# A change to a kernel

A Trainium2 kernel in Tile for eight cores. Each change is traced through the code before it is run; then its result is given, and at the end why.

## The inputs

From the reference program:

~~~python
D_MODEL = 1024
BATCH = 1
SEQ = 1024
DEPTH = 1
GRID_W = 64
CTX_LEN = 256
DA_HEADS = 4
DA_HEAD_DIM = 64
DA_V_DIM = 2 * DA_HEAD_DIM
DA_WIDTH = DA_HEADS * DA_V_DIM
HG_HEADS = 4
HG_HEAD_DIM = 128
HG_WIDTH = HG_HEADS * HG_HEAD_DIM
MIX_WIDTH = DA_WIDTH + HG_WIDTH
IN_WIDTH = 3 * DA_WIDTH + 5 * HG_WIDTH
SPLITS = (DA_WIDTH, 2 * DA_WIDTH, 3 * DA_WIDTH, 3 * DA_WIDTH + HG_WIDTH,
          3 * DA_WIDTH + 2 * HG_WIDTH, 3 * DA_WIDTH + 3 * HG_WIDTH, 3 * DA_WIDTH + 4 * HG_WIDTH)
CTX_KV_END = 3 * DA_WIDTH + 3 * HG_WIDTH
CTX_SPLITS = (DA_WIDTH, 2 * DA_WIDTH, 2 * DA_WIDTH + HG_WIDTH, 2 * DA_WIDTH + 2 * HG_WIDTH)
CHUNK = 64
Q_BLOCK = 128
N_EXPERTS = 16
CAPACITY_FACTOR = 2
EXPERT_FF = 1024
ROPE_THETA = 10000.0
NORM_EPS = 1e-6
kernel_name = "hybrid_diffattn_hgrn2_ecmoe_dit_layer"
_drawn_inputs = setup_float32
def setup_float32(seed: int = 0) -> dict:
    key = jax.random.key(0)
    ks = jax.random.split(key, 24)
    D = D_MODEL
    def nrm(k, shape, scale):
        return jax.random.normal(k, shape, jnp.float32) * scale
    return {
        "x": nrm(ks[0], (BATCH, SEQ, D), 1.0),
        "c": nrm(ks[1], (BATCH, D), 1.0),
        "ctx": nrm(ks[2], (BATCH, CTX_LEN, D), 1.0),
        "c_ctx": nrm(ks[3], (D,), 1.0),
        "w_ada": nrm(ks[4], (DEPTH, D, 6 * D), 0.5 * D ** -0.5),
        "b_ada": nrm(ks[5], (DEPTH, 6 * D), 0.02),
        "norm_pre_mix": 1.0 + nrm(ks[6], (DEPTH, D), 0.05),
        "norm_post_mix": 1.0 + nrm(ks[7], (DEPTH, D), 0.05),
        "norm_pre_ffn": 1.0 + nrm(ks[8], (DEPTH, D), 0.05),
        "norm_post_ffn": 1.0 + nrm(ks[9], (DEPTH, D), 0.05),
        "w_in": nrm(ks[10], (DEPTH, D, IN_WIDTH), D ** -0.5),
        "da_lambda_q1": nrm(ks[11], (DEPTH, DA_HEAD_DIM), 0.1),
        "da_lambda_k1": nrm(ks[12], (DEPTH, DA_HEAD_DIM), 0.1),
        "da_lambda_q2": nrm(ks[13], (DEPTH, DA_HEAD_DIM), 0.1),
        "da_lambda_k2": nrm(ks[14], (DEPTH, DA_HEAD_DIM), 0.1),
        "da_subln": 1.0 + nrm(ks[15], (DEPTH, DA_V_DIM), 0.05),
        "hg_lower_bound": nrm(ks[16], (DEPTH + 1, 2, HG_WIDTH), 0.5),
        "hg_norm": 1.0 + nrm(ks[17], (DEPTH, HG_HEAD_DIM), 0.05),
        "w_out": nrm(ks[18], (DEPTH, MIX_WIDTH, D), MIX_WIDTH ** -0.5),
        "w_router": nrm(ks[19], (DEPTH, D, N_EXPERTS), D ** -0.5),
        "w_gate": nrm(ks[20], (DEPTH, N_EXPERTS, D, EXPERT_FF), D ** -0.5),
        "w_up": nrm(ks[21], (DEPTH, N_EXPERTS, D, EXPERT_FF), D ** -0.5),
        "w_down": nrm(ks[22], (DEPTH, N_EXPERTS, EXPERT_FF, D), EXPERT_FF ** -0.5),
    }
def setup_float32(seed=0):
    import zlib
    import numpy as np
    out = dict(_drawn_inputs(seed))
    spreads = {}
    factors = {'norm_post_ffn': 3.816,
     'da_lambda_k1': 2.731,
     'da_lambda_q2': 3.598,
     'da_lambda_k2': 4.412,
     'da_subln': 2.896}
    for name, (base, spread) in spreads.items():
        noise = np.random.default_rng([zlib.crc32(name.encode()), seed]).standard_normal(out[name].shape)
        drawn = base * np.exp(spread * noise) if base else spread * noise
        out[name] = jnp.asarray(drawn.astype(out[name].dtype))
    for name, factor in factors.items():
        out[name] = (out[name] * factor).astype(out[name].dtype)
    return out
def setup_inputs():
    return {k: jnp.asarray(v).astype(jnp.bfloat16) for k, v in setup_float32(0).items()}
~~~

## The kernel

This version passes the check below. Parts that the changes do not touch are left out, as marked.

~~~python
import numpy as np
import ml_dtypes
from concourse import mybir
import concourse.bass as bass
from concourse.kernels.custom_comms.mesh import (
    tile_mesh_allgather_device,
    tile_mesh_alltoall_device,
)
dt = mybir.dt
Alu = mybir.AluOpType
AF = mybir.ActivationFunctionType
AX = mybir.AxisListType
F16, F32, BF = dt.float16, dt.float32, dt.bfloat16
RG = [list(range(8))]
EPS = 1e-6
def input_shard_spec():
    a = ("core_a", "core_b", "hbm")
    return {
        "w_gate": (None, a, None, None),
        "w_up": (None, a, None, None),
        "w_down": (None, a, None, None),
    }
def _tables():
# ... lines 24 to 40 left out
    mask = np.tile(mask, (1, 4))
    tri = (s <= r).astype(np.float64)
    iot = np.tile(np.arange(128)[None], (128, 1))
    c16 = np.concatenate([ident, perm, tri, iot], 1).astype(np.float16)
    return rope, jm, mask, c16, ident.astype(np.float32), ident.astype(ml_dtypes.bfloat16)
def kernel(tc, ins, outs):
    nc = tc.nc
    V, A, G, T = nc.vector, nc.scalar, nc.gpsimd, nc.tensor
    pid = nc.partition_id()
    hd = pid // 2
    dr = pid % 2
# ... lines 52 to 54 left out
    mask_d = nc.inline_tensor(mask_np, name="mask_c")
    c16_d = nc.inline_tensor(c16_np, name="c16_c")
    id32_d = nc.inline_tensor(id32_np, name="id32_c")
    idb_d = nc.inline_tensor(idb_np, name="idb_c")
    from contextlib import ExitStack
    with ExitStack() as st:
        P = st.enter_context(tc.sbuf_pool(name="persist", bufs=1))
        W = st.enter_context(tc.sbuf_pool(name="wts", bufs=1))
        PS = st.enter_context(tc.psum_pool(name="ps", bufs=2))
        def big(name, dtype=F32):
            n = 1536 if dtype == F32 else 3072
            return PS.tile([128, n], dtype, name=name, tag="big")
        def small(name, dtype=F32):
            n = 512 if dtype == F32 else 1024
            return PS.tile([128, n], dtype, name=name, tag="s")
        def rsqrt(out, ss, scale, tmp):
            A.activation(tmp, ss, AF.Ln, bias=eps[:, 0:1], scale=scale)
            A.activation(out, tmp, AF.Exp, scale=-0.5)
        c16 = P.tile([128, 512], F16, name="c16")
        id32 = P.tile([128, 128], F32, name="id32")
        idb = P.tile([128, 128], BF, name="idb")
        jd = P.tile([128, 128], F16, name="jd")
        eps = P.tile([128, 1], F32, name="eps")
        ones16 = P.tile([128, 128], BF, name="ones16")
        rows = P.tile([42, 128], BF, name="rows")
        cols = P.tile([128, 42], F32, name="cols")
        ident, perm, tri, iot = (c16[:, i * 128 : (i + 1) * 128] for i in range(4))
        V.memset(eps[:], EPS)
        V.memset(ones16[:], 1.0)
        phA = ExitStack()
        A0 = phA.enter_context(tc.sbuf_pool(name="pA", bufs=1))
        phX = ExitStack()
        X0 = phX.enter_context(tc.sbuf_pool(name="pX", bufs=1))
        cin = X0.tile([128, 8, 2], BF, name="cin")
        nc.sync.dma_start(out=cin[:, :, 0], in_=ins["c"][0].rearrange("(p k) -> p k", k=8))
        nc.sync.dma_start(out=cin[:, :, 1], in_=ins["c_ctx"].rearrange("(p k) -> p k", k=8))
        for i, n in enumerate(("norm_pre_mix", "norm_post_mix", "norm_pre_ffn", "norm_post_ffn")):
            nc.scalar.dma_start(out=rows[8 * i : 8 * i + 8, :], in_=ins[n][0].rearrange("(k c) -> k c", c=128))
# ... lines 93 to 102 left out
        wa = X0.tile([128, 6, 8, 128], BF, name="wa")
# ... lines 104 to 108 left out
        xr = X0.tile([128, 8, 1024], F16, name="xr")
        xrc = X0.tile([128, 2, 1024], F16, name="xrc")
        xro = X0.tile([128, 1024], F16, name="xro")
        xown = P.tile([128, 1024], BF, name="xown")
        ssx = P.tile([128, 11], F32, name="ssx")
        rx = P.tile([128, 11], F32, name="rx")
        rt = P.tile([128, 11], F32, name="rt")
        junk = P.tile([128, 1024], BF, name="junk")
        def prep(src, idx, dst, x=None):
            if x is None:
                x = X0.tile([128, 1024], BF, name="xin", tag="xin", bufs=4)
            nc.sync.dma_start(out=x[:], in_=src)
            if idx % 2 == 0:
                A.activation(junk[:], x[:], AF.Square, accum_out=ssx[:, idx : idx + 1])
            else:
                j2 = X0.tile([128, 1024], BF, name="junk2", tag="junk2", bufs=1)
                V.tensor_tensor_reduce(
                    out=j2[:], in0=x[:], in1=x[:], scale=1.0, scalar=0.0, op0=Alu.mult, op1=Alu.add,
                    accum_out=ssx[:, idx : idx + 1],
                )
            rsqrt(rx[:, idx : idx + 1], ssx[:, idx : idx + 1], 1.0 / 1024, rt[:, idx : idx + 1])
            V.tensor_scalar(out=dst, in0=x[:], scalar1=rx[:, idx : idx + 1], scalar2=None, op0=Alu.mult)
        for j in range(2):
            prep(ins["ctx"][0, bass.ds(dr * (128 - 256 * j) + 128 * j, 128), :], 8 + j, xrc[:, j])
        for j in range(8):
            prep(ins["x"][0, bass.ds(dr * (896 - 256 * j) + 128 * j, 128), :], j, xr[:, j])
        wv = ins["w_in"][0].rearrange("(k p) x -> p k x", p=128)
        win = {}
        for n, off in (("f", dr * 512 + (hd * 128 + 1536)), ("k", hd * 128 + 512), ("q", hd * 128), ("hq", hd * 128 + 3072)):
            win[n] = A0.tile([128, 8, 128], BF, name="w_" + n)
            nc.sync.dma_start(out=win[n][:], in_=wv[:, :, bass.ds(off, 128)])
        wvi = A0.tile([128, 8, 256], BF, name="wvi")
        nc.sync.dma_start(out=wvi[:, :, 0:128], in_=wv[:, :, bass.ds(hd * 128 + 1024, 128)])
        nc.sync.dma_start(out=wvi[:, :, 128:256], in_=wv[:, :, bass.ds(hd * 128 + 2560, 128)])
        rope = A0.tile([128, 2, 1024], F16, name="rope")
        nc.scalar.dma_start(out=rope[:], in_=rope_d.rearrange("d p c t -> p d c t")[:, bass.ds(dr, 1)].rearrange("p d c t -> p (d c) t"))
        cosT, sinT = rope[:, 0], rope[:, 1]
        msk = A0.tile([128, 512], dt.uint16, name="msk")
        nc.scalar.dma_start(out=msk[:], in_=mask_d[:, :])
        nc.scalar.dma_start(out=id32[:], in_=id32_d[:, :])
        for m in (2, 3, 4, 5):
            nc.sync.dma_start(out=wa[:, m], in_=wav[:, :, bass.ds(pid * 128 + m * 1024, 128)])
        prep(ins["x"][0, bass.ds(pid * 128, 128), :], 10, xro[:], x=xown)
        wg_in = A0.tile([128, 8, 512], BF, name="wg_in")
        nc.sync.dma_start(out=wg_in[:], in_=wv[:, :, 3584:4096])
        lamr = A0.tile([128, 4, 64], BF, name="lamr")
        for i, n in enumerate(("da_lambda_q1", "da_lambda_k1", "da_lambda_q2", "da_lambda_k2")):
            nc.scalar.dma_start(out=lamr[:, i, :], in_=ins[n][0:1, :].to_broadcast([128, 64]))
        pc = small("pc", BF)
        T.transpose(pc[:, 0:42], rows[:, :], idb[0:42, 0:42])
        V.tensor_copy(out=cols[:], in_=pc[:, 0:42])
        csg = X0.tile([128, 16], F32, name="csg")
        cs16 = X0.tile([128, 8, 2], F16, name="cs16")
        def sigmoid_chain(dst, src, scale=-1.0):
            A.activation(dst, src, AF.Exp, scale=scale)
            V.tensor_scalar(out=dst, in0=dst, scalar1=1e18, scalar2=None, op0=Alu.min)
            A.activation(dst, dst, AF.Ln, bias=1.0)
            A.activation(dst, dst, AF.Exp, scale=-1.0)
        sigmoid_chain(csg[:], cin[:].rearrange("p k c -> p (k c)"))
        V.tensor_tensor(out=cs16[:].rearrange("p k c -> p (k c)"), in0=csg[:], in1=cin[:].rearrange("p k c -> p (k c)"), op=Alu.mult)
        modA = P.tile([128, 4], F32, name="modA")
        modB = P.tile([128, 4], F32, name="modB")
        modAall = P.tile([128, 8, 4], F32, name="modAall")
        modBall = P.tile([128, 8, 4], F32, name="modBall")
# ... lines 173 to 178 left out
        gs1 = P.tile([128, 2, 8], F32, name="gs1")
        sh1 = P.tile([128, 2, 8], F32, name="sh1")
# ... lines 181 to 184 left out
        hT = A0.tile([128, 8, 1280], F16, name="hT")
# ... lines 186 to 208 left out
        hTo = P.tile([128, 8, 128], F16, name="hTo")
# ... lines 210 to 218 left out
        for m in range(2, 6):
            for k in range(8):
                T.matmul(pm2[:, 2 * m : 2 * m + 2], lhsT=wa[:, m, k, :], rhs=cs16[:, k, :], start=(k == 0), stop=(k == 7))
            V.tensor_scalar(out=modB[:, m - 2 : m - 1], in0=pm2[:, 2 * m : 2 * m + 1], scalar1=cols[:, 32 + m : 33 + m], scalar2=None, op0=Alu.add)
        tile_mesh_allgather_device(tc, modBall[:], modB[:], "R p f -> S p R f", replica_groups=RG)
        phX.close()
        SEG = ((0, 512), (512, 512), (1024, 256))
        H0 = phA.enter_context(tc.sbuf_pool(name="pH", bufs=1))
        def proj(w, name, lo, n):
            ps = big(name)
            for k in range(8):
                o = 0
                while o < n:
                    w_ = min(512, n - o)
                    T.matmul(ps[:, o : o + w_], lhsT=w[:, k, :], rhs=hT[:, k, lo + o : lo + o + w_], start=(k == 0), stop=(k == 7))
                    o += w_
            return ps
        zps = proj(win["f"], "zps", 0, 1280)
        e = H0.tile([128, 1280], F32, name="e")
        sigmoid_chain(e[:], zps[:, 0:1280])
        lbc = P.tile([128, 3], F32, name="lbc")
        V.tensor_tensor(out=lbc[:, 0:1], in0=cols[:, 41:42], in1=cols[:, 40:41], op=Alu.subtract)
        A.activation(lbc[:, 0:1], lbc[:, 0:1], AF.Exp)
        V.tensor_scalar(out=lbc[:, 0:1], in0=lbc[:, 0:1], scalar1=1e18, scalar2=1.0, op0=Alu.min, op1=Alu.add)
        V.reciprocal(out=lbc[:, 0:1], in_=lbc[:, 0:1])
        V.tensor_scalar(out=lbc[:, 1:2], in0=lbc[:, 0:1], scalar1=-1.0, scalar2=1.0, op0=Alu.mult, op1=Alu.add)
        V.tensor_scalar(out=lbc[:, 2:3], in0=lbc[:, 0:1], scalar1=1.0, scalar2=-1.0, op0=Alu.mult, op1=Alu.add)
        lf = H0.tile([128, 1280], F32, name="lf")
        A.activation(lf[:], e[:], AF.Ln, bias=lbc[:, 0:1], scale=lbc[:, 1:2])
        kk = H0.tile([128, 1280], F16, name="kk")
        V.tensor_scalar(out=kk[:], in0=e[:], scalar1=lbc[:, 2:3], scalar2=lbc[:, 1:2], op0=Alu.mult, op1=Alu.add)
        V.tensor_scalar(out=lf[:], in0=lf[:], scalar1=-5.4, scalar2=None, op0=Alu.max)
        zero = P.tile([128, 1], F32, name="zero")
        V.memset(zero[:], 0.0)
        B = H0.tile([128, 1280], F32, name="B")
        V.tensor_tensor_scan(out=B[:], data0=lf[:], data1=zero[:, 0:1].to_broadcast([128, 1280]), initial=0.0, op0=Alu.add, op1=Alu.add)
        kps = proj(win["k"], "kps", 0, 1280)
        kT = H0.tile([128, 1280], F16, name="kT")
        kraw = H0.tile([128, 1024], F16, name="kraw")
# ... lines 258 to 263 left out
        qraw = H0.tile([128, 512], F16, name="qraw")
        A.activation(qraw[:], qps[:, 0:512], AF.Copy)
        def rope_apply(dst, raw, cs, sn, shp):
            pr = small("pr")
            T.matmul(pr[:], lhsT=perm, rhs=raw, start=True, stop=True)
            t1 = H0.tile([128, 512], F16, name="rt1", tag="rt1", bufs=2)
            t2 = H0.tile([128, 512], F16, name="rt2", tag="rt2", bufs=2)
            v = (lambda a: a.rearrange("p (j t) -> p j t", t=64)) if shp else (lambda a: a)
            V.tensor_tensor(out=v(t1[:]), in0=v(pr[:]), in1=sn, op=Alu.mult)
            V.tensor_tensor(out=v(t2[:]), in0=v(raw), in1=cs, op=Alu.mult)
            V.tensor_tensor(out=dst, in0=t1[:], in1=t2[:], op=Alu.add)
        qT = H0.tile([128, 512], F16, name="qT")
# ... lines 276 to 280 left out
        vi = H0.tile([128, 10, 256], F16, name="vi")
        for g5 in range(2):
            pv = big("pv")
            for i in range(5):
                for k in range(8):
                    tt = g5 * 5 + i
                    T.matmul(pv[:, i * 256 : i * 256 + 256], lhsT=hT[:, k, tt * 128 : tt * 128 + 128], rhs=wvi[:, k, :], start=(k == 0), stop=(k == 7))
            A.activation(vi[:, g5 * 5 : g5 * 5 + 5, :].rearrange("p a b -> p (a b)"), pv[:, 0:1280], AF.Copy)
        hqps = proj(win["hq"], "hqps", 256, 1024)
        hq = H0.tile([128, 1024], F16, name="hq")
        A.activation(hq[:], hqps[:, 0:1024], AF.Copy)
        lam = P.tile([128, 4], F32, name="lam")
        lt = P.tile([128, 2, 64], F32, name="lt")
        V.tensor_tensor(out=lt[:], in0=lamr[:, 0:4:2, :], in1=lamr[:, 1:4:2, :], op=Alu.mult)
        V.tensor_reduce(out=lam[:, 0:2], in_=lt[:], axis=AX.X, op=Alu.add)
        A.activation(lam[:, 0:2], lam[:, 0:2], AF.Exp)
        V.tensor_tensor(out=lam[:, 2:3], in0=lam[:, 1:2], in1=lam[:, 0:1], op=Alu.subtract)
        V.tensor_scalar(out=lam[:, 2:3], in0=lam[:, 2:3], scalar1=-0.2, scalar2=None, op0=Alu.add)
        sub8 = P.tile([128, 1], F32, name="sub8")
        V.tensor_scalar(out=sub8[:], in0=cols[:, 38:39], scalar1=0.8, scalar2=None, op0=Alu.mult)
        sda = P.tile([128, 8, 64], F16, name="sda")
        rda = P.tile([128, 8, 64], F16, name="rda")
        for i in range(4):
            dg = []
            Ps = []
            for sub in range(2):
                sps = big("sps")
# ... lines 308 to 310 left out
                mx = H0.tile([128, 1], F32, name="mx", tag="mx", bufs=3)
                V.tensor_reduce(out=mx[:], in_=sps[:, 0:1280], axis=AX.X, op=Alu.max)
                nm = H0.tile([128, 1], F32, name="nm", tag="nm", bufs=3)
                V.tensor_scalar(out=nm[:], in0=mx[:], scalar1=-0.125, scalar2=None, op0=Alu.mult)
                p16 = H0.tile([128, 1280], F16, name="p16", tag="p16", bufs=4)
                sm = H0.tile([128, 1], F32, name="sm", tag="sm", bufs=4)
# ... lines 317 to 320 left out
                d_ = H0.tile([128, 128], F16, name="dg", tag="dg", bufs=4)
                V.tensor_scalar(out=d_[:], in0=ident, scalar1=sm[:, 0:1], scalar2=None, op0=Alu.mult)
                dg.append(d_)
                Ps.append(p16)
            aps = big("aps")
            for kt in range(10):
                for sub in range(2):
                    T.matmul(aps[:, kt * 128 : kt * 128 + 128], lhsT=Ps[sub][:, kt * 128 : kt * 128 + 128], rhs=dg[sub][:], start=(sub == 0), stop=(sub == 1))
            aT = H0.tile([128, 1280], F16, name="aT", tag="aT", bufs=2)
            if i % 2 == 0:
                V.tensor_copy(out=aT[:], in_=aps[:, 0:1280])
            else:
                A.activation(aT[:], aps[:, 0:1280], AF.Copy)
            po = small("po")
            for kt in range(10):
                T.matmul(po[:, 0:128], lhsT=aT[:, kt * 128 : kt * 128 + 128], rhs=vi[:, kt, 0:128], start=(kt == 0), stop=(kt == 9))
            so = H0.tile([128, 3], F32, name="so", tag="so", bufs=2)
            jo = H0.tile([128, 128], F32, name="jo", tag="jo", bufs=2)
            A.activation(jo[:], po[:, 0:128], AF.Square, accum_out=so[:, 0:1])
            rsqrt(so[:, 1:2], so[:, 0:1], 1.0 / 128, so[:, 2:3])
            od = H0.tile([128, 128], F16, name="od", tag="od", bufs=2)
# ... lines 342 to 350 left out
        kw = H0.tile([128, 1280], F16, name="kw")
        x32 = H0.tile([128, 1024], F32, name="x32", tag="x32", bufs=2)
        xw = H0.tile([128, 1280], F16, name="xw", tag="xw", bufs=2)
        A.activation(xw[:, 0:256], B[:, 0:256], AF.Exp, bias=B[:, 255:256], scale=-1.0)
        r3 = lambda a: a.rearrange("p (n c) -> p n c", c=32)
        V.tensor_tensor(out=r3(x32[:]), in0=Bl[:, :, 31:32].to_broadcast([128, 32, 32]), in1=Bl, op=Alu.subtract)
        A.activation(xw[:, 256:1280], x32[:], AF.Exp)
        V.tensor_tensor(out=kw[:], in0=kk[:], in1=xw[:], op=Alu.mult)
        gch = H0.tile([128, 32], F32, name="gch")
        V.tensor_tensor(out=gch[:], in0=Bl[:, :, 31], in1=Bp[:, :, 31], op=Alu.subtract)
        A.activation(gch[:], gch[:], AF.Exp)
        qpad = H0.tile([128, 8, 4, 128], F16, name="qpad")
        G.memset(qpad[:].rearrange("p a b c -> p (a b c)"), 0.0)
        x32b = H0.tile([128, 1024], F32, name="x32", tag="x32", bufs=2)
        V.tensor_tensor(out=r3(x32b[:]), in0=Bl, in1=Bp[:, :, 31:32].to_broadcast([128, 32, 32]), op=Alu.subtract)
        xq = H0.tile([128, 1280], F16, name="xw", tag="xw", bufs=2)
# ... lines 367 to 371 left out
        x32c = H0.tile([128, 1024], F32, name="x32", tag="x32", bufs=2)
        V.tensor_tensor(out=r3(x32c[:]), in0=Bl, in1=Bl[:, :, 15:16].to_broadcast([128, 32, 32]), op=Alu.subtract)
        ep = H0.tile([128, 1024], BF, name="ep")
        en = H0.tile([128, 1024], BF, name="en")
        ep32 = H0.tile([128, 1024], F32, name="ep32", tag="x32", bufs=2)
        A.activation(ep32[:], x32c[:], AF.Exp)
        V.tensor_tensor(out=ep[:], in0=hq[:], in1=ep32[:], op=Alu.mult)
        en32 = H0.tile([128, 1024], F32, name="en32", tag="x32", bufs=2)
        A.activation(en32[:], x32c[:], AF.Exp, scale=-1.0)
        V.tensor_tensor(out=en[:], in0=kk[:, 256:1280], in1=en32[:], op=Alu.mult)
        kTok = H0.tile([128, 10, 128], F16, name="kTok")
# ... lines 383 to 387 left out
        Sall = H0.tile([128, 32, 128], F16, name="Sall")
# ... lines 389 to 391 left out
        V.tensor_copy(out=Sall[:, 0], in_=ps0[:, 0:128])
# ... lines 393 to 405 left out
        scT = H0.tile([128, 1024], F16, name="scT")
# ... lines 407 to 413 left out
        shg = P.tile([128, 8, 128], F16, name="shg")
        rhg = P.tile([128, 8, 128], F16, name="rhg")
        for g in range(2):
# ... lines 417 to 423 left out
            oT = H0.tile([128, 512], F16, name="oT", tag="oT", bufs=2)
# ... lines 425 to 428 left out
            for i in range(4):
                j = g * 4 + i
                V.tensor_copy(out=shg[:, bass.ds(dr * (7 - 2 * j) + j, 1), :].rearrange("p a b -> p (a b)"), in_=pf2[:, i * 128 : i * 128 + 128])
        sg = P.tile([128, 512], F16, name="sg")
        pg = small("pg")
        for h in range(4):
            for k in range(8):
                T.matmul(pg[:, h * 128 : h * 128 + 128], lhsT=wg_in[:, k, h * 128 : h * 128 + 128], rhs=hTo[:, k, :], start=(k == 0), stop=(k == 7))
        sgt = H0.tile([128, 512], F32, name="sgt")
        sigmoid_chain(sgt[:], pg[:])
        V.scalar_tensor_tensor(out=sg[:], in0=sgt[:], scalar=cols[:, 39:40], in1=pg[:], op0=Alu.mult, op1=Alu.mult)
        vec = P.tile([128, 4, 8], F32, name="vec")
        V.tensor_tensor(out=vec[:, 0], in0=modBall[:, :, 0], in1=cols[:, 8:16], op=Alu.mult)
        V.tensor_scalar(out=vec[:, 1], in0=modBall[:, :, 2], scalar1=1.0, scalar2=None, op0=Alu.add)
        V.tensor_tensor(out=vec[:, 1], in0=vec[:, 1], in1=cols[:, 16:24], op=Alu.mult)
        V.tensor_copy(out=vec[:, 2], in_=modBall[:, :, 1])
        V.tensor_tensor(out=vec[:, 3], in0=modBall[:, :, 3], in1=cols[:, 24:32], op=Alu.mult)
        bc = [P.tile([128, 1024], F32 if i == 0 else F16, name=f"bc{i}") for i in range(4)]
        for i in range(4):
            for g in range(2):
                pb = small("pb")
                for k4 in range(4):
                    k = g * 4 + k4
                    T.transpose(pb[:, k4 * 128 : k4 * 128 + 128], vec[:, i, k : k + 1].to_broadcast([128, 128]), id32[:])
                A.activation(bc[i][:, g * 512 : g * 512 + 512], pb[:], AF.Copy)
        tile_mesh_alltoall_device(tc, rda[:], sda[:], replica_groups=RG)
        tile_mesh_alltoall_device(tc, rhg[:], shg[:], replica_groups=RG)
        phA.close()
        Q0 = st.enter_context(tc.sbuf_pool(name="pB", bufs=1))
        wo = Q0.tile([128, 8, 1024], BF, name="wo", tag="ga", bufs=2)
        nc.sync.dma_start(out=wo[:], in_=ins["w_out"][0].rearrange("(k p) x -> p k x", p=128))
        wr = Q0.tile([128, 8, 16], BF, name="wr")
        nc.sync.dma_start(out=wr[:], in_=ins["w_router"][0].rearrange("(k p) x -> p k x", p=128))
        wts = []
        for e_ in range(2):
            row = []
            for n in ("w_gate", "w_up", "w_down"):
                w_ = Q0.tile([128, 8, 1024], BF, name=f"{n}{e_}")
                nc.sync.dma_start(out=w_[:], in_=ins[n][0, e_].rearrange("(k p) f -> p k f", p=128))
                row.append(w_)
            wts.append(row)
        osum = Q0.tile([128, 4, 128], F32, name="osum")
        V.tensor_tensor(out=osum[:], in0=rhg[:, 0:8:2, :], in1=rhg[:, 1:8:2, :], op=Alu.add)
        osq = Q0.tile([128, 512], BF, name="osq")
        A.activation(osq[:], osum[:].rearrange("p a b -> p (a b)"), AF.Square)
        pss = small("pss")
        T.matmul(pss[:], lhsT=ones16[:], rhs=osq[:], start=True, stop=True)
        rr = Q0.tile([128, 512], F32, name="rr", tag="t4", bufs=3)
        rsqrt(rr[:], pss[:], 1.0 / 128, rr[:])
        V.tensor_tensor(out=rr[:], in0=rr[:], in1=sg[:], op=Alu.mult)
        yin = Q0.tile([128, 512], F16, name="yin")
        V.tensor_tensor(out=yin[:], in0=rr[:], in1=osum[:].rearrange("p a b -> p (a b)"), op=Alu.mult)
# ... lines 481 to 485 left out
        st2 = Q0.tile([128, 8], F32, name="st2")
        A.activation(junk[:], yps[:, 0:1024], AF.Square, accum_out=st2[:, 0:1])
        rsqrt(st2[:, 1:2], st2[:, 0:1], 1.0 / 1024, st2[:, 2:3])
        x1 = Q0.tile([128, 1024], F32, name="x1")
        V.scalar_tensor_tensor(out=x1[:], in0=yps[:, 0:1024], scalar=st2[:, 1:2], in1=bc[0][:], op0=Alu.mult, op1=Alu.mult)
        V.tensor_tensor(out=x1[:], in0=x1[:], in1=xown[:], op=Alu.add)
        A.activation(junk[:], x1[:], AF.Square, accum_out=st2[:, 3:4])
        rsqrt(st2[:, 4:5], st2[:, 3:4], 1.0 / 1024, st2[:, 5:6])
        wrs = Q0.tile([128, 8, 16], F32, name="wrs")
        V.tensor_tensor(out=wrs[:], in0=wr[:], in1=vec[:, 1].unsqueeze(2).to_broadcast([128, 8, 16]), op=Alu.mult)
        wr32 = Q0.tile([128, 8, 16], F32, name="wr32")
        V.tensor_copy(out=wr32[:], in_=wr[:])
        x1T = Q0.tile([128, 8, 128], F32, name="x1T", tag="t4", bufs=3)
        for g in range(2):
            px = small("px")
            for k4 in range(4):
                k = g * 4 + k4
# ... lines 503 to 507 left out
        lgb = Q0.tile([128, 16], F32, name="lgb")
        V.tensor_copy(out=lgb[:], in_=plg[:, 16:32])
# ... lines 510 to 512 left out
        lg = Q0.tile([128, 16], F32, name="lg")
        V.scalar_tensor_tensor(out=lg[:], in0=plg2[:, 0:16], scalar=st2[:, 4:5], in1=lgb[:], op0=Alu.mult, op1=Alu.add)
        sm2 = Q0.tile([128, 4], F32, name="sm2")
        V.tensor_reduce(out=sm2[:, 0:1], in_=lg[:], axis=AX.X, op=Alu.max, negate=True)
        aff = Q0.tile([128, 16], F32, name="aff")
        A.activation(aff[:], lg[:], AF.Exp, bias=sm2[:, 0:1], accum_out=sm2[:, 1:2])
        V.reciprocal(out=sm2[:, 2:3], in_=sm2[:, 1:2])
        V.tensor_scalar(out=aff[:], in0=aff[:], scalar1=sm2[:, 2:3], scalar2=None, op0=Alu.mult)
        afm = Q0.tile([128, 8, 2], F32, name="afm")
        h2f = Q0.tile([128, 1024], F32, name="h2f", tag="t4", bufs=3)
        h2 = Q0.tile([128, 1024], BF, name="h2")
        V.scalar_tensor_tensor(out=h2f[:], in0=x1[:], scalar=st2[:, 4:5], in1=bc[1][:], op0=Alu.mult, op1=Alu.mult)
        V.tensor_tensor(out=h2[:], in0=h2f[:], in1=bc[2][:], op=Alu.add)
        h2a = Q0.tile([128, 8, 1024], BF, name="h2a", tag="ga", bufs=2)
        tile_mesh_allgather_device(tc, h2a[:], h2[:], "R p f -> S p R f", replica_groups=RG)
        tile_mesh_alltoall_device(tc, afm[:], aff[:].rearrange("p (s e) -> p s e", e=2), replica_groups=RG)
        rk = Q0.tile([128, 8, 2], F32, name="rk")
        for e_ in range(2):
            abc = Q0.tile([128, 1024], F32, name="abc", tag="t4", bufs=3)
            for g in range(2):
                pb = small("pbr")
                for k4 in range(4):
                    T.transpose(pb[:, k4 * 128 : k4 * 128 + 128], afm[:, g * 4 + k4, e_ : e_ + 1].to_broadcast([128, 128]), id32[:])
                A.activation(abc[:, g * 512 : g * 512 + 512], pb[:], AF.Copy)
            for t_ in range(8):
                V.tensor_scalar(out=junk[:], in0=abc[:], scalar1=afm[:, t_, e_ : e_ + 1], scalar2=0.0, op0=Alu.is_gt, op1=Alu.add, accum_out=rk[:, t_, e_ : e_ + 1])
        mk = Q0.tile([128, 8, 2], F16, name="mk")
        V.tensor_scalar(out=mk[:], in0=rk[:], scalar1=128.0, scalar2=None, op0=Alu.is_lt)
        one16 = Q0.tile([128, 128], F16, name="one16")
        V.memset(one16[:], 1.0)
        pp = small("pp")
        T.matmul(pp[:, 0:16], lhsT=tri, rhs=mk[:].rearrange("p a b -> p (a b)"), start=True, stop=False)
        for t_ in range(7):
# ... lines 546 to 549 left out
        sl = Q0.tile([128, 8, 2], F32, name="sl")
        V.tensor_tensor(out=sl[:].rearrange("p a b -> p (a b)"), in0=pp[:, 0:16], in1=mk[:].rearrange("p a b -> p (a b)"), op=Alu.mult)
        V.tensor_scalar(out=sl[:], in0=sl[:], scalar1=-1.0, scalar2=None, op0=Alu.add)
        oh = Q0.tile([128, 8, 2, 128], BF, name="oh")
        for t_ in range(8):
            for e_ in range(2):
                V.tensor_scalar(out=oh[:, t_, e_], in0=iot, scalar1=sl[:, t_, e_ : e_ + 1], scalar2=None, op0=Alu.is_equal)
        xinT = Q0.tile([128, 8, 256], BF, name="xinT")
        for k2 in range(4):
# ... lines 559 to 565 left out
            else:
                A.activation(xinT[:, k2 * 2 : k2 * 2 + 2].rearrange("p a b -> p (a b)"), pxi[:], AF.Copy)
        owT = Q0.tile([128, 2, 1024], BF, name="owT")
        for e_ in range(2):
            pw = small("pw", BF)
            ow = Q0.tile([128, 8, 128], BF, name="ow", tag="ow", bufs=1)
            for t_ in range(8):
                V.tensor_scalar(out=ow[:, t_], in0=iot, scalar1=sl[:, t_, e_ : e_ + 1], scalar2=afm[:, t_, e_ : e_ + 1], op0=Alu.is_equal, op1=Alu.mult)
                T.transpose(pw[:, t_ * 128 : t_ * 128 + 128], ow[:, t_], idb[:])
            V.tensor_copy(out=owT[:, e_], in_=pw[:])
        ye = []
        for e_ in range(2):
            wg, wu, wd = wts[e_]
            hid = Q0.tile([128, 1024], BF, name="hid", tag="hid", bufs=1)
            for g in range(2):
                pG = big("pG")
                for k in range(8):
                    T.matmul(pG[:, 0:512], lhsT=xinT[:, k, e_ * 128 : e_ * 128 + 128], rhs=wg[:, k, g * 512 : g * 512 + 512], start=(k == 0), stop=(k == 7))
                for k in range(8):
                    T.matmul(pG[:, 512:1024], lhsT=xinT[:, k, e_ * 128 : e_ * 128 + 128], rhs=wu[:, k, g * 512 : g * 512 + 512], start=(k == 0), stop=(k == 7))
                sgm = Q0.tile([128, 512], BF, name="sgm", tag="sgm", bufs=2)
                A.activation(sgm[:], pG[:, 0:512], AF.Silu)
                V.tensor_tensor(out=hid[:, g * 512 : g * 512 + 512], in0=sgm[:], in1=pG[:, 512:1024], op=Alu.mult)
            hidT = Q0.tile([128, 8, 128], BF, name="hidT", tag="hidT", bufs=1)
            ph = small("ph", BF)
            for k in range(8):
                T.transpose(ph[:, k * 128 : k * 128 + 128], hid[:, k * 128 : k * 128 + 128], idb[:])
            V.tensor_copy(out=hidT[:].rearrange("p a b -> p (a b)"), in_=ph[:])
            py = big("py")
            for g in range(2):
                for k in range(8):
                    T.matmul(py[:, g * 512 : g * 512 + 512], lhsT=hidT[:, k, :], rhs=wd[:, k, g * 512 : g * 512 + 512], start=(k == 0), stop=(k == 7))
            y_ = Q0.tile([128, 1024], BF, name="y_", tag="y_", bufs=2)
            A.activation(y_[:], py[:, 0:1024], AF.Copy)
            ye.append(y_)
        fs = Q0.tile([128, 8, 1024], BF, name="fs", tag="ga", bufs=2)
        fr = Q0.tile([128, 8, 1024], BF, name="fr", tag="ga", bufs=2)
        for t_ in range(8):
            pf_ = big("pf_")
            for g in range(2):
                for e_ in range(2):
                    T.matmul(pf_[:, g * 512 : g * 512 + 512], lhsT=owT[:, e_, t_ * 128 : t_ * 128 + 128], rhs=ye[e_][:, g * 512 : g * 512 + 512], start=(e_ == 0), stop=(e_ == 1))
            if t_ % 2:
# ... lines 609 to 616 left out
        st3 = Q0.tile([128, 4], F32, name="st3")
        A.activation(junk[:], pz[:, 0:1024], AF.Square, accum_out=st3[:, 0:1])
        rsqrt(st3[:, 1:2], st3[:, 0:1], 1.0 / 1024, st3[:, 2:3])
        fo = Q0.tile([128, 1024], F32, name="fo", tag="t4", bufs=3)
        V.scalar_tensor_tensor(out=fo[:], in0=pz[:, 0:1024], scalar=st3[:, 1:2], in1=bc[3][:], op0=Alu.mult, op1=Alu.mult)
        of = Q0.tile([128, 1024], BF, name="of")
        V.tensor_tensor(out=of[:], in0=fo[:], in1=x1[:], op=Alu.add)
        oa = Q0.tile([128, 8, 1024], BF, name="oa", tag="ga", bufs=2)
        tile_mesh_allgather_device(tc, oa[:], of[:], "R p f -> S p R f", replica_groups=RG)
        nc.sync.dma_start(out=outs[0][0].rearrange("(r p) f -> p r f", p=128), in_=oa[:])
~~~

## The check

Each version is built for the chip and then run in the instruction-level simulator with its race detector on. The run must end, and the outputs must be finite and agree with the reference within bounds. A version can fail by a data race, a semaphore race, a deadlock, NaN or inf, wrong values, a read of memory that it has not written, or a refusal by the build. The simulator fills memory that was never written with NaN and refuses most reads of bytes that still belong to an earlier tile. Tile gives a tile its slot at its first write; tiles of one tag take their slots in the order in which the code first writes them, while other ready work may be reordered; a deadlock over slots is found when the kernel is built.

## Change 1, to the kernel above

~~~diff
--- before.py
+++ after.py
@@ -59,7 +59,7 @@
     from contextlib import ExitStack
     with ExitStack() as st:
         P = st.enter_context(tc.sbuf_pool(name="persist", bufs=1))
-        W = st.enter_context(tc.sbuf_pool(name="wts", bufs=1))
+        W = st.enter_context(tc.sbuf_pool(name="wts", bufs=1, side="right"))
         PS = st.enter_context(tc.psum_pool(name="ps", bufs=2))
         def big(name, dtype=F32):
             n = 1536 if dtype == F32 else 3072
@@ -79,10 +79,12 @@
         rows = P.tile([42, 128], BF, name="rows")
         cols = P.tile([128, 42], F32, name="cols")
         ident, perm, tri, iot = (c16[:, i * 128 : (i + 1) * 128] for i in range(4))
+        A.preload_act_table_set("natural_log_exp_and_others")
         V.memset(eps[:], EPS)
         V.memset(ones16[:], 1.0)
         phA = ExitStack()
-        A0 = phA.enter_context(tc.sbuf_pool(name="pA", bufs=1))
+        phI = ExitStack()
+        A0 = phI.enter_context(tc.sbuf_pool(name="pI", bufs=1, side="right"))
         phX = ExitStack()
         X0 = phX.enter_context(tc.sbuf_pool(name="pX", bufs=1))
         cin = X0.tile([128, 8, 2], BF, name="cin")
@@ -114,24 +116,35 @@
         rx = P.tile([128, 11], F32, name="rx")
         rt = P.tile([128, 11], F32, name="rt")
         junk = P.tile([128, 1024], BF, name="junk")
-        def prep(src, idx, dst, x=None):
+        xt = {}
+        def load_x(src, idx, x=None):
             if x is None:
-                x = X0.tile([128, 1024], BF, name="xin", tag="xin", bufs=4)
+                x = X0.tile([128, 1024], BF, name="xin", tag="xin", bufs=6)
             nc.sync.dma_start(out=x[:], in_=src)
-            if idx % 2 == 0:
-                A.activation(junk[:], x[:], AF.Square, accum_out=ssx[:, idx : idx + 1])
-            else:
-                j2 = X0.tile([128, 1024], BF, name="junk2", tag="junk2", bufs=1)
-                V.tensor_tensor_reduce(
-                    out=j2[:], in0=x[:], in1=x[:], scale=1.0, scalar=0.0, op0=Alu.mult, op1=Alu.add,
-                    accum_out=ssx[:, idx : idx + 1],
-                )
-            rsqrt(rx[:, idx : idx + 1], ssx[:, idx : idx + 1], 1.0 / 1024, rt[:, idx : idx + 1])
-            V.tensor_scalar(out=dst, in0=x[:], scalar1=rx[:, idx : idx + 1], scalar2=None, op0=Alu.mult)
+            xt[idx] = x
+        def prep(idxs, dsts):
+            lo, hi = idxs[0], idxs[-1] + 1
+            for i in idxs:
+                if i % 2 == 0:
+                    A.activation(junk[:], xt[i][:], AF.Square, accum_out=ssx[:, i : i + 1])
+                else:
+                    j2 = X0.tile([128, 1024], BF, name="junk2", tag="junk2", bufs=1)
+                    V.tensor_tensor_reduce(
+                        out=j2[:], in0=xt[i][:], in1=xt[i][:], scale=1.0, scalar=0.0, op0=Alu.mult, op1=Alu.add,
+                        accum_out=ssx[:, i : i + 1],
+                    )
+            rsqrt(rx[:, lo:hi], ssx[:, lo:hi], 1.0 / 1024, rt[:, lo:hi])
+            for i, d in zip(idxs, dsts):
+                V.tensor_scalar(out=d, in0=xt[i][:], scalar1=rx[:, i : i + 1], scalar2=None, op0=Alu.mult)
         for j in range(2):
-            prep(ins["ctx"][0, bass.ds(dr * (128 - 256 * j) + 128 * j, 128), :], 8 + j, xrc[:, j])
-        for j in range(8):
-            prep(ins["x"][0, bass.ds(dr * (896 - 256 * j) + 128 * j, 128), :], j, xr[:, j])
+            load_x(ins["ctx"][0, bass.ds(dr * (128 - 256 * j) + 128 * j, 128), :], 8 + j)
+        for j in range(4):
+            load_x(ins["x"][0, bass.ds(dr * (896 - 256 * j) + 128 * j, 128), :], j)
+        prep([8, 9], [xrc[:, 0], xrc[:, 1]])
+        prep([0, 1, 2, 3], [xr[:, j] for j in range(4)])
+        for j in range(4, 8):
+            load_x(ins["x"][0, bass.ds(dr * (896 - 256 * j) + 128 * j, 128), :], j)
+        prep([4, 5, 6, 7], [xr[:, j] for j in range(4, 8)])
         wv = ins["w_in"][0].rearrange("(k p) x -> p k x", p=128)
         win = {}
         for n, off in (("f", dr * 512 + (hd * 128 + 1536)), ("k", hd * 128 + 512), ("q", hd * 128), ("hq", hd * 128 + 3072)):
@@ -143,17 +156,25 @@
         rope = A0.tile([128, 2, 1024], F16, name="rope")
         nc.scalar.dma_start(out=rope[:], in_=rope_d.rearrange("d p c t -> p d c t")[:, bass.ds(dr, 1)].rearrange("p d c t -> p (d c) t"))
         cosT, sinT = rope[:, 0], rope[:, 1]
-        msk = A0.tile([128, 512], dt.uint16, name="msk")
-        nc.scalar.dma_start(out=msk[:], in_=mask_d[:, :])
         nc.scalar.dma_start(out=id32[:], in_=id32_d[:, :])
         for m in (2, 3, 4, 5):
             nc.sync.dma_start(out=wa[:, m], in_=wav[:, :, bass.ds(pid * 128 + m * 1024, 128)])
-        prep(ins["x"][0, bass.ds(pid * 128, 128), :], 10, xro[:], x=xown)
+        load_x(ins["x"][0, bass.ds(pid * 128, 128), :], 10, x=xown)
+        prep([10], [xro[:]])
         wg_in = A0.tile([128, 8, 512], BF, name="wg_in")
         nc.sync.dma_start(out=wg_in[:], in_=wv[:, :, 3584:4096])
         lamr = A0.tile([128, 4, 64], BF, name="lamr")
         for i, n in enumerate(("da_lambda_q1", "da_lambda_k1", "da_lambda_q2", "da_lambda_k2")):
             nc.scalar.dma_start(out=lamr[:, i, :], in_=ins[n][0:1, :].to_broadcast([128, 64]))
+        def wload(pool, n, e_, tag=None):
+            w_ = pool.tile([128, 8, 1024], BF, name=f"{n}{e_}", tag=tag or f"{n}{e_}")
+            src = ins["w_out"][0] if n == "w_out" else ins[n][0, e_]
+            src = src.rearrange("(k p) f -> p k f", p=128)
+            for q_ in range(2):
+                nc.sync.dma_start(out=w_[:, 4 * q_ : 4 * q_ + 4], in_=src[:, 4 * q_ : 4 * q_ + 4])
+            return w_
+        wo = wload(W, "w_out", 0)
+        wt = {("w_gate", 0): wload(W, "w_gate", 0)}
         pc = small("pc", BF)
         T.transpose(pc[:, 0:42], rows[:, :], idb[0:42, 0:42])
         V.tensor_copy(out=cols[:], in_=pc[:, 0:42])
@@ -223,7 +244,7 @@
         tile_mesh_allgather_device(tc, modBall[:], modB[:], "R p f -> S p R f", replica_groups=RG)
         phX.close()
         SEG = ((0, 512), (512, 512), (1024, 256))
-        H0 = phA.enter_context(tc.sbuf_pool(name="pH", bufs=1))
+        H0 = phA.enter_context(tc.sbuf_pool(name="pH", bufs=1, reuse_waits="tile"))
         def proj(w, name, lo, n):
             ps = big(name)
             for k in range(8):
@@ -233,6 +254,8 @@
                     T.matmul(ps[:, o : o + w_], lhsT=w[:, k, :], rhs=hT[:, k, lo + o : lo + o + w_], start=(k == 0), stop=(k == 7))
                     o += w_
             return ps
+        msk = H0.tile([128, 512], dt.uint16, name="msk")
+        nc.scalar.dma_start(out=msk[:], in_=mask_d[:, :])
         zps = proj(win["f"], "zps", 0, 1280)
         e = H0.tile([128, 1280], F32, name="e")
         sigmoid_chain(e[:], zps[:, 0:1280])
@@ -289,6 +312,14 @@
         hqps = proj(win["hq"], "hqps", 256, 1024)
         hq = H0.tile([128, 1024], F16, name="hq")
         A.activation(hq[:], hqps[:, 0:1024], AF.Copy)
+        sg = P.tile([128, 512], F16, name="sg")
+        pg = small("pg")
+        for h in range(4):
+            for k in range(8):
+                T.matmul(pg[:, h * 128 : h * 128 + 128], lhsT=wg_in[:, k, h * 128 : h * 128 + 128], rhs=hTo[:, k, :], start=(k == 0), stop=(k == 7))
+        sgt = H0.tile([128, 512], F32, name="sgt")
+        sigmoid_chain(sgt[:], pg[:])
+        V.scalar_tensor_tensor(out=sg[:], in0=sgt[:], scalar=cols[:, 39:40], in1=pg[:], op0=Alu.mult, op1=Alu.mult)
         lam = P.tile([128, 4], F32, name="lam")
         lt = P.tile([128, 2, 64], F32, name="lt")
         V.tensor_tensor(out=lt[:], in0=lamr[:, 0:4:2, :], in1=lamr[:, 1:4:2, :], op=Alu.mult)
@@ -298,6 +329,10 @@
         V.tensor_scalar(out=lam[:, 2:3], in0=lam[:, 2:3], scalar1=-0.2, scalar2=None, op0=Alu.add)
         sub8 = P.tile([128, 1], F32, name="sub8")
         V.tensor_scalar(out=sub8[:], in0=cols[:, 38:39], scalar1=0.8, scalar2=None, op0=Alu.mult)
+        phI.close()
+        W2 = st.enter_context(tc.sbuf_pool(name="wts2", bufs=1, side="right", reuse_waits="tile"))
+        wt[("w_up", 0)] = wload(W2, "w_up", 0)
+        wt[("w_down", 0)] = wload(W2, "w_down", 0)
         sda = P.tile([128, 8, 64], F16, name="sda")
         rda = P.tile([128, 8, 64], F16, name="rda")
         for i in range(4):
@@ -322,15 +357,16 @@
                 V.tensor_scalar(out=d_[:], in0=ident, scalar1=sm[:, 0:1], scalar2=None, op0=Alu.mult)
                 dg.append(d_)
                 Ps.append(p16)
-            aps = big("aps")
-            for kt in range(10):
-                for sub in range(2):
-                    T.matmul(aps[:, kt * 128 : kt * 128 + 128], lhsT=Ps[sub][:, kt * 128 : kt * 128 + 128], rhs=dg[sub][:], start=(sub == 0), stop=(sub == 1))
             aT = H0.tile([128, 1280], F16, name="aT", tag="aT", bufs=2)
-            if i % 2 == 0:
-                V.tensor_copy(out=aT[:], in_=aps[:, 0:1280])
-            else:
-                A.activation(aT[:], aps[:, 0:1280], AF.Copy)
+            for lo, n in SEG:
+                aps = small("aps")
+                for o in range(0, n, 128):
+                    for sub in range(2):
+                        T.matmul(aps[:, o : o + 128], lhsT=Ps[sub][:, lo + o : lo + o + 128], rhs=dg[sub][:], start=(sub == 0), stop=(sub == 1))
+                if lo == 512:
+                    A.activation(aT[:, lo : lo + n], aps[:, 0:n], AF.Copy)
+                else:
+                    V.tensor_copy(out=aT[:, lo : lo + n], in_=aps[:, 0:n])
             po = small("po")
             for kt in range(10):
                 T.matmul(po[:, 0:128], lhsT=aT[:, kt * 128 : kt * 128 + 128], rhs=vi[:, kt, 0:128], start=(kt == 0), stop=(kt == 9))
@@ -429,14 +465,6 @@
             for i in range(4):
                 j = g * 4 + i
                 V.tensor_copy(out=shg[:, bass.ds(dr * (7 - 2 * j) + j, 1), :].rearrange("p a b -> p (a b)"), in_=pf2[:, i * 128 : i * 128 + 128])
-        sg = P.tile([128, 512], F16, name="sg")
-        pg = small("pg")
-        for h in range(4):
-            for k in range(8):
-                T.matmul(pg[:, h * 128 : h * 128 + 128], lhsT=wg_in[:, k, h * 128 : h * 128 + 128], rhs=hTo[:, k, :], start=(k == 0), stop=(k == 7))
-        sgt = H0.tile([128, 512], F32, name="sgt")
-        sigmoid_chain(sgt[:], pg[:])
-        V.scalar_tensor_tensor(out=sg[:], in0=sgt[:], scalar=cols[:, 39:40], in1=pg[:], op0=Alu.mult, op1=Alu.mult)
         vec = P.tile([128, 4, 8], F32, name="vec")
         V.tensor_tensor(out=vec[:, 0], in0=modBall[:, :, 0], in1=cols[:, 8:16], op=Alu.mult)
         V.tensor_scalar(out=vec[:, 1], in0=modBall[:, :, 2], scalar1=1.0, scalar2=None, op0=Alu.add)
@@ -454,19 +482,12 @@
         tile_mesh_alltoall_device(tc, rda[:], sda[:], replica_groups=RG)
         tile_mesh_alltoall_device(tc, rhg[:], shg[:], replica_groups=RG)
         phA.close()
-        Q0 = st.enter_context(tc.sbuf_pool(name="pB", bufs=1))
-        wo = Q0.tile([128, 8, 1024], BF, name="wo", tag="ga", bufs=2)
-        nc.sync.dma_start(out=wo[:], in_=ins["w_out"][0].rearrange("(k p) x -> p k x", p=128))
+        Q0 = st.enter_context(tc.sbuf_pool(name="pB", bufs=1, reuse_waits="tile"))
         wr = Q0.tile([128, 8, 16], BF, name="wr")
         nc.sync.dma_start(out=wr[:], in_=ins["w_router"][0].rearrange("(k p) x -> p k x", p=128))
-        wts = []
-        for e_ in range(2):
-            row = []
-            for n in ("w_gate", "w_up", "w_down"):
-                w_ = Q0.tile([128, 8, 1024], BF, name=f"{n}{e_}")
-                nc.sync.dma_start(out=w_[:], in_=ins[n][0, e_].rearrange("(k p) f -> p k f", p=128))
-                row.append(w_)
-            wts.append(row)
+        for n in ("w_gate", "w_up"):
+            wt[(n, 1)] = wload(Q0, n, 1)
+        wts = lambda e_: [wt[(n, e_)] for n in ("w_gate", "w_up", "w_down")]
         osum = Q0.tile([128, 4, 128], F32, name="osum")
         V.tensor_tensor(out=osum[:], in0=rhg[:, 0:8:2, :], in1=rhg[:, 1:8:2, :], op=Alu.add)
         osq = Q0.tile([128, 512], BF, name="osq")
@@ -493,6 +514,7 @@
         rsqrt(st2[:, 4:5], st2[:, 3:4], 1.0 / 1024, st2[:, 5:6])
         wrs = Q0.tile([128, 8, 16], F32, name="wrs")
         V.tensor_tensor(out=wrs[:], in0=wr[:], in1=vec[:, 1].unsqueeze(2).to_broadcast([128, 8, 16]), op=Alu.mult)
+        A.preload_act_table_set("natural_log_exp_and_others")
         wr32 = Q0.tile([128, 8, 16], F32, name="wr32")
         V.tensor_copy(out=wr32[:], in_=wr[:])
         x1T = Q0.tile([128, 8, 128], F32, name="x1T", tag="t4", bufs=3)
@@ -523,9 +545,10 @@
         h2 = Q0.tile([128, 1024], BF, name="h2")
         V.scalar_tensor_tensor(out=h2f[:], in0=x1[:], scalar=st2[:, 4:5], in1=bc[1][:], op0=Alu.mult, op1=Alu.mult)
         V.tensor_tensor(out=h2[:], in0=h2f[:], in1=bc[2][:], op=Alu.add)
-        h2a = Q0.tile([128, 8, 1024], BF, name="h2a", tag="ga", bufs=2)
+        h2a = Q0.tile([128, 8, 1024], BF, name="h2a")
         tile_mesh_allgather_device(tc, h2a[:], h2[:], "R p f -> S p R f", replica_groups=RG)
         tile_mesh_alltoall_device(tc, afm[:], aff[:].rearrange("p (s e) -> p s e", e=2), replica_groups=RG)
+        wt[("w_down", 1)] = wload(W, "w_down", 1, tag="w_out0")
         rk = Q0.tile([128, 8, 2], F32, name="rk")
         for e_ in range(2):
             abc = Q0.tile([128, 1024], F32, name="abc", tag="t4", bufs=3)
@@ -534,8 +557,17 @@
                 for k4 in range(4):
                     T.transpose(pb[:, k4 * 128 : k4 * 128 + 128], afm[:, g * 4 + k4, e_ : e_ + 1].to_broadcast([128, 128]), id32[:])
                 A.activation(abc[:, g * 512 : g * 512 + 512], pb[:], AF.Copy)
+            Gs = []
             for t_ in range(8):
-                V.tensor_scalar(out=junk[:], in0=abc[:], scalar1=afm[:, t_, e_ : e_ + 1], scalar2=0.0, op0=Alu.is_gt, op1=Alu.add, accum_out=rk[:, t_, e_ : e_ + 1])
+                G_ = Q0.tile([128, 1024], BF, name="G_", tag="G_", bufs=8)
+                eng = G if t_ % 3 == 2 else V
+                eng.tensor_scalar(out=G_[:], in0=abc[:], scalar1=afm[:, t_, e_ : e_ + 1], scalar2=None, op0=Alu.is_lt)
+                Gs.append(G_)
+            prk = small("prk")
+            for t_ in range(8):
+                for u_ in range(8):
+                    T.matmul(prk[:, t_ : t_ + 1], lhsT=Gs[u_][:, t_ * 128 : t_ * 128 + 128], rhs=ones16[:, 0:1], start=(u_ == 0), stop=(u_ == 7))
+            V.tensor_copy(out=rk[:, :, e_], in_=prk[:, 0:8])
         mk = Q0.tile([128, 8, 2], F16, name="mk")
         V.tensor_scalar(out=mk[:], in0=rk[:], scalar1=128.0, scalar2=None, op0=Alu.is_lt)
         one16 = Q0.tile([128, 128], F16, name="one16")
@@ -568,38 +600,44 @@
         owT = Q0.tile([128, 2, 1024], BF, name="owT")
         for e_ in range(2):
             pw = small("pw", BF)
-            ow = Q0.tile([128, 8, 128], BF, name="ow", tag="ow", bufs=1)
+            ow = Q0.tile([128, 8, 128], BF, name="ow", tag="t4", bufs=3)
             for t_ in range(8):
                 V.tensor_scalar(out=ow[:, t_], in0=iot, scalar1=sl[:, t_, e_ : e_ + 1], scalar2=afm[:, t_, e_ : e_ + 1], op0=Alu.is_equal, op1=Alu.mult)
                 T.transpose(pw[:, t_ * 128 : t_ * 128 + 128], ow[:, t_], idb[:])
             V.tensor_copy(out=owT[:, e_], in_=pw[:])
         ye = []
+        hTs = []
         for e_ in range(2):
-            wg, wu, wd = wts[e_]
-            hid = Q0.tile([128, 1024], BF, name="hid", tag="hid", bufs=1)
+            wg, wu, wd = wts(e_)
+            hid = Q0.tile([128, 1024], BF, name="hid", tag="hid", bufs=2)
             for g in range(2):
                 pG = big("pG")
                 for k in range(8):
-                    T.matmul(pG[:, 0:512], lhsT=xinT[:, k, e_ * 128 : e_ * 128 + 128], rhs=wg[:, k, g * 512 : g * 512 + 512], start=(k == 0), stop=(k == 7))
-                for k in range(8):
-                    T.matmul(pG[:, 512:1024], lhsT=xinT[:, k, e_ * 128 : e_ * 128 + 128], rhs=wu[:, k, g * 512 : g * 512 + 512], start=(k == 0), stop=(k == 7))
+                    for w_, o in ((wg, 0), (wu, 512)):
+                        T.matmul(pG[:, o : o + 512], lhsT=xinT[:, k, e_ * 128 : e_ * 128 + 128], rhs=w_[:, k, g * 512 : g * 512 + 512], start=(k == 0), stop=(k == 7))
                 sgm = Q0.tile([128, 512], BF, name="sgm", tag="sgm", bufs=2)
                 A.activation(sgm[:], pG[:, 0:512], AF.Silu)
                 V.tensor_tensor(out=hid[:, g * 512 : g * 512 + 512], in0=sgm[:], in1=pG[:, 512:1024], op=Alu.mult)
-            hidT = Q0.tile([128, 8, 128], BF, name="hidT", tag="hidT", bufs=1)
+            hTs.append(hid)
+        A.preload_act_table_set("natural_log_exp_and_others")
+        for e_ in range(2):
+            wd = wts(e_)[2]
+            hid = hTs[e_]
+            hidT = Q0.tile([128, 8, 128], BF, name="hidT", tag="hidT", bufs=2)
             ph = small("ph", BF)
             for k in range(8):
                 T.transpose(ph[:, k * 128 : k * 128 + 128], hid[:, k * 128 : k * 128 + 128], idb[:])
             V.tensor_copy(out=hidT[:].rearrange("p a b -> p (a b)"), in_=ph[:])
             py = big("py")
-            for g in range(2):
-                for k in range(8):
+            for k in range(8):
+                for g in range(2):
                     T.matmul(py[:, g * 512 : g * 512 + 512], lhsT=hidT[:, k, :], rhs=wd[:, k, g * 512 : g * 512 + 512], start=(k == 0), stop=(k == 7))
             y_ = Q0.tile([128, 1024], BF, name="y_", tag="y_", bufs=2)
-            A.activation(y_[:], py[:, 0:1024], AF.Copy)
+            A.activation(y_[:, 0:512], py[:, 0:512], AF.Copy)
+            V.tensor_copy(out=y_[:, 512:1024], in_=py[:, 512:1024])
             ye.append(y_)
-        fs = Q0.tile([128, 8, 1024], BF, name="fs", tag="ga", bufs=2)
-        fr = Q0.tile([128, 8, 1024], BF, name="fr", tag="ga", bufs=2)
+        fs = W.tile([128, 8, 1024], BF, name="fs", tag="w_gate0")
+        fr = W2.tile([128, 8, 1024], BF, name="fr", tag="w_up0")
         for t_ in range(8):
             pf_ = big("pf_")
             for g in range(2):
@@ -621,6 +659,6 @@
         V.scalar_tensor_tensor(out=fo[:], in0=pz[:, 0:1024], scalar=st3[:, 1:2], in1=bc[3][:], op0=Alu.mult, op1=Alu.mult)
         of = Q0.tile([128, 1024], BF, name="of")
         V.tensor_tensor(out=of[:], in0=fo[:], in1=x1[:], op=Alu.add)
-        oa = Q0.tile([128, 8, 1024], BF, name="oa", tag="ga", bufs=2)
+        oa = Q0.tile([128, 8, 1024], BF, name="oa", tag="w_gate1")
         tile_mesh_allgather_device(tc, oa[:], of[:], "R p f -> S p R f", replica_groups=RG)
         nc.sync.dma_start(out=outs[0][0].rearrange("(r p) f -> p r f", p=128), in_=oa[:])
~~~

### Trace

1. Hunks in order.
   - `W` goes to `side="right"`.
   - One table preload is added. `A0` becomes pool `pI` on the right under `phI`.
   - `prep` splits into `load_x` and a batched `prep`; `xin` goes from 4 to 6 slots.
   - `msk` moves to `H0`. `wload` fills `wo` and `w_gate0` in `W`.
   - `pH` gets `reuse_waits="tile"`. The `sg` block moves ahead of the attention loop.
   - `phI.close()` is followed by `W2` with `w_up0` and `w_down0`.
   - `aps` becomes three `small` tiles.
   - `pB` holds only `w_gate1` and `w_up1`; `w_down1` takes tag `w_out0`; `h2a` stands alone.
   - Ranks come from `G_` and matmuls.
   - `ow` joins `t4`. The expert loop is split in two. `fs`, `fr`, `oa` take weight tags.

2. Batched `prep`. The loads run 8, 9, 0, 1, 2, 3, which is exactly six `xin` slots. `prep([8, 9])` gives `lo, hi` = 8, 10, and `prep([0..3])` gives 0, 4. Columns `ssx[:, lo:hi]` are all written by the per-index square before `rsqrt`. Load 4 takes the slot of 8, whose last reader (the scaling `tensor_scalar`) stands earlier and needs only loads already issued. Load 7 takes the slot of 1. Index 10 uses `xown` and `rx[:, 10:11]`. No cycle on the sync queue.

3. Does anything read `pI` after `phI.close()`? Its printed tiles are `win`, `wvi`, `rope`, `wg_in`, `lamr`, `hT`. `hT` and `win` end with `hqps`; `wvi` ends in the `vi` loop; `lamr` ends at `lt`. `wg_in` would have been read late, but the `pg` matmuls moved ahead of the close. `msk`, needed around `scT`, moved to `H0`. `hTo` is in `P`. Rope is used around `kraw` and `qT`, before the close. The q, rope and score lines are partly left out; nothing printed crosses the close.

4. Moved `sg`: inputs `hTo`, `cols[:, 39:40]` and `wg_in` are written before it. `pg` has tag `s` and is read by `sigmoid_chain` and the vector op, then released. `sg` is read much later with `rr`. Order holds.

5. Pool nesting. Right side: `W`, `pI` closed, then `W2`. Left: `P`, `pX` closed, `pH` closed, then `pB`. `st` closes `pB`, `W2`, `PS`, `W`, `P`, so each side closes last-in first-out.

6. Space in the middle phase: `P` 27744, `W` 32768, `pI` 8192+4096+4096+8192+512+20480 = 45568, `pH` about 100352. The sum is 206432 of 224−16 = about 208 KiB. It fits, barring unseen tiles.

7. Space in the last phase, closer, in bytes with 32-byte rounding.
   - `P`: up to `cols` 2784, `xown` 2048, statistics 192, `junk` 2048, mod tiles 320, `gs1`/`sh1` 128, `hTo` 2048, scalars and `lt` 640, `sda`/`rda` 2048, `shg`/`rhg` 4096, `sg` 1024, `vec` 128, `bc` 10240. Sum 27744.
   - `W` plus `W2`: 65536.
   - `pB`: weights 32768, `wr` 256, `osum` 2048, `osq` 1024, `t4` 12288, `yin` 1024, `x1` 4096, `wrs`/`wr32` 1024, `h2` 2048, `h2a` 16384, `G_` 16384, `one16` 256, `oh`, `xinT`, `owT` 12288, `hid` 4096, `sgm` 2048, `hidT` 4096, `y_` 4096, `of` 2048, small tiles 512. Sum 118784.
   
   The total is 212064 against about 212,800: about 750 bytes left. Against the old version: that one held six weights and two `ga` slots (131072) plus 51200 other and 27744, or 210016. Growth is 2048. Unseen SBUF tiles would count in both; the printed total fits, but narrowly.

8. Ranks. Before: count over j of `abc[j] > afm[p]`. Now `G_[s, j] = abc[j] < afm[s, u]`, and the matmul sums over s and u: `prk[p, t] = Σ_u Σ_s G_u[s, t*128+p]`, the count of tokens larger than token (t, p). Same number, same strictness. Sums up to 1024 of exact ones in fp32 are exact. Column t opens with `start` at u = 0; the Trainium skill's PSUM page says that clears the bits of the whole bank, not the data, and column t−1 is complete by then. At t = 7, columns 0 to 6 still hold their sums. The gpsimd forms (t = 2, 5) read and write SBUF only. `G_` has 8 slots; the second expert's G_0 waits for the first's 64 matmuls, which wait for nothing later.

9. `aps` in tag `s`, one bank each: columns of 512, 512, 256. Each 128-column pair opens and closes before the next. `po`, the fourth tile, takes the second piece's slot, whose reader is the scalar copy issued before. Every column 0 to 1279 of `aT` is written before `po` reads. No cycle.

10. Interleaved accumulation: `pG` halves 0:512 and 512:1024 are separate 2 KiB banks, so a `start` in one leaves the other's bits. The same holds for `py`. The split evacuation puts scalar on bank 0 and vector on bank 1: no collision.

11. Expert loop split: `hid` has 2 slots for two live tiles; `hidT` and `y_` have 2. `wts(e_)` finds all six keys; `("w_down", 1)` is written before. `pw` and `ow`: `t4` order is rr, x1T, h2f, abc, abc, ow, ow, fo. The first `ow` waits on `h2f`, already consumed into `h2`; the second on the first `abc`.

12. Weight-slot reuse. `w_down1` waits for the `w_out` matmuls, which precede `x1`. `fs` waits for `w_gate0`, `oa` for `w_gate1`, `fr` for `w_up0`: all last read in the first expert loop. Could a peer write `fr` or `h2a` while this core still uses the bytes? The old code also received into recycled `ga` slots; its collective has ready signals that peers wait for, tied to the destination tile. What `h2a` waits for over `pH` bytes under `reuse_waits="tile"` is left to the builder; `pH` readers end before its inputs exist on this core.

13. Table preloads: the one after the Silu loop precedes only Copy and later Square/Ln/Exp; the Trainium skill puts cheap functions in every set and says the back end places any load that an activation needs. A preload changes no value.

14. Weighing: no value, order or slot fault was found. The riskiest points are the about 750 spare bytes and remote writes to recycled memory; the first closes on the sum in step 7, and the riskiest new access, `fr` in `tag="w_up0"`, closes on the first expert loop's reads preceding it together with the collective's ready signals. The forecast is that the version passes; if not, the build refuses for space.

Verdict before the run: it passes the check (chance of passing: 77 in 100).

### Result

The version passed the check.

## Why change 1 passed

A near version deadlocked:

~~~text
concourse.bass_interp.DeadlockException: Deadlock detected!
Tile fr_1909 (needed by I-1959, InstRemoteDMABroadcastHostgenTriggerAnt from custom_comms/mesh.py::135) is waiting for a slot of tag 'w_up0' of pool 'wts2' (bufs=1); all of that tag's slots are held by w_up0_726.
Tile G__1453 (needed by I-1454, InstTensorScalarPtr from kernel.py::564) is waiting for a slot of tag 'G_' (without tag= or offset=, a tile's tag is its name) of pool 'pB' (bufs=6); all of that tag's slots are held by G__1441, G__1443, G__1445, G__1447, G__1449, G__1451.
If the tiles on a line above must be live at the same time, raise bufs= for their tag or give some of them another tag.
[cut]
~~~

From that version to this one:

~~~diff
--- before.py
+++ after.py
@@ -560,5 +560,5 @@
             Gs = []
             for t_ in range(8):
-                G_ = Q0.tile([128, 1024], BF, name="G_", tag="G_", bufs=6)
+                G_ = Q0.tile([128, 1024], BF, name="G_", tag="G_", bufs=8)
                 eng = G if t_ % 3 == 2 else V
                 eng.tensor_scalar(out=G_[:], in0=abc[:], scalar1=afm[:, t_, e_ : e_ + 1], scalar2=None, op0=Alu.is_lt)
@@ -601,5 +601,5 @@
         for e_ in range(2):
             pw = small("pw", BF)
-            ow = Q0.tile([128, 8, 128], BF, name="ow", tag="ow", bufs=1)
+            ow = Q0.tile([128, 8, 128], BF, name="ow", tag="t4", bufs=3)
             for t_ in range(8):
                 V.tensor_scalar(out=ow[:, t_], in0=iot, scalar1=sl[:, t_, e_ : e_ + 1], scalar2=afm[:, t_, e_ : e_ + 1], op0=Alu.is_equal, op1=Alu.mult)
~~~

The easiest place to break is the rank loop. `Gs` collects eight tiles before any matmul, and every column `prk[:, t_ : t_ + 1]` sums over `Gs[u_]` for u_ = 0 to 7. G_ number 0 is still read at t_ = 7, while even the first column needs number 7, so all eight must be live at once. `tag="G_", bufs=8` gives them a slot each.

With `bufs=6` the message shows it. Six G_ tiles hold all the slots, and G__1453, the seventh, which I-1454 needs, waits for a slot. No held tile can be released, because its readers at t_ = 1 to 7 stand behind the column that needs the seventh tile. The `fr_1909` line is likely a consequence: its slot is held by `w_up0_726`, whose last reads come after the ranks. The rule, that a slot is freed only after its tile's last reader, comes from Tile's slot handling; the message shows only which tiles hold the slots. The build stops there, so nothing reaches a chip.

The second hunk likely pays for the slots. Two more cost 4096 bytes, and moving `ow` into `t4` returns 2048. By the printed tiles, eight slots with a separate `ow` would come to 214112 against about 212,800 (not run).

The trace in hindsight. The forecast was right. Steps 8 and 11 cover the deciding place, but step 8 checks only the reuse by the second expert and never says that one expert needs eight live tiles; step 14 ranks space and `fr` instead. Step 8 is false in "waits for the first's 64 matmuls": the last reader of G_0 is t_ = 7, u_ = 0, the 57th of 64. Step 1 counts one added table preload where the diff adds three: at the start, after `wrs` and after the Silu loop. The sums in steps 6 and 7 recount correctly to 206432, 212064 and 2048.

Step 4 on `hTo` and step 12 on the `w_out` matmuls rest on left-out lines; step 12 also leaves `reuse_waits="tile"` to the builder. The pass settles, for the check only, the space doubt and the doubt over remote writes into `fr` and `h2a`.

To carry over. When a loop first builds a list of tiles of one tag and a later loop reads the whole list for each output, count the tiles live at once and require `bufs` to be at least that number. Then add up the bytes that the extra slots cost.
